# A change to a kernel

A Trainium2 kernel in raw Bass. Each change is traced through the code before it is run; then its result is given, and at the end why.

## The inputs

From the reference program:

~~~python
D_MODEL = 1024
BATCH = 1
SEQ = 512
DEPTH = 2
N_MIXERS = 2
N_RET = (DEPTH + 1) // 2
N_S5 = DEPTH // 2
RET_HEADS = 4
RET_DK = D_MODEL // RET_HEADS
RET_DV = 2 * RET_DK
RET_QK = RET_HEADS * RET_DK
RET_V = RET_HEADS * RET_DV
RET_PROJ = 2 * RET_QK + 2 * RET_V
RET_CHUNK = 128
ROPE_BASE = 10000.0
S5_GROUP = 16
S5_GROUPS = D_MODEL // S5_GROUP
S5_STATE = 64
DT_MIN = 1e-3
DT_MAX = 1e-1
D_FF = 2816
CONV_W = 3
EPS = 1e-6
GRID_W = 64
CTX_LEN = 256
N_FOURIER_GROUPS = 4
FOURIER_GROUP_DIM = D_MODEL // 8
FOURIER_WIDTH = N_FOURIER_GROUPS * FOURIER_GROUP_DIM
N_SGU_HEADS = 4
SGU_HEAD_DIM = D_MODEL // 8
SGU_WIDTH = N_SGU_HEADS * SGU_HEAD_DIM
CHUNK = 128
EVEN_IN_WIDTH = FOURIER_WIDTH + 2 * SGU_WIDTH
EVEN_OUT_WIDTH = FOURIER_WIDTH + SGU_WIDTH
NA_HEADS = 16
NA_HEAD_DIM = D_MODEL // NA_HEADS
WIN_H = 8
WIN_W = 16
N_MOD = 6
NEG_INF = -1e30
N_EVEN = (DEPTH + 1) // 2
N_ODD = DEPTH // 2
_drawn_inputs = setup_inputs
def setup_inputs(seed=0):
    out = dict(first_inputs(seed))
    for name, value in second_inputs(seed + 1).items():
        if name != "x":
            out[name + "_2"] = value
    return out
def setup_inputs(seed=0):
    import zlib
    import numpy as np
    out = dict(_drawn_inputs(seed))
    spreads = {}
    factors = {'s5_lam_re': 8.0,
     's5_c_im': 2.816,
     'ffn_conv_b': 5.138,
     'even_b_s_2': 3.402,
     'odd_q_g_2': 8.0,
     'odd_k_g_2': 8.0,
     'odd_rpb_2': 8.0,
     'ffn_conv_b_2': 8.0}
    for name, (base, spread) in spreads.items():
        noise = np.random.default_rng([zlib.crc32(name.encode()), seed]).standard_normal(out[name].shape)
        drawn = base * np.exp(spread * noise) if base else spread * noise
        out[name] = __import__('jax').numpy.asarray(drawn.astype(out[name].dtype))
    for name, factor in factors.items():
        out[name] = (out[name] * factor).astype(out[name].dtype)
    return out
~~~

## The kernel

This version passes the check below. Parts that the changes do not touch are left out, as marked.

~~~python
import math
from contextlib import ExitStack
import numpy as np
import concourse.bass as bass
from concourse import mybir
F = mybir.dt.float32
R = mybir.dt.float32r
B16 = mybir.dt.bfloat16
I32 = mybir.dt.int32
ALU = mybir.AluOpType
ACT = mybir.ActivationFunctionType
AX = mybir.AxisListType.X
P = 128
L = 512
# ... lines 15 to 41 left out
def ada_when(a):
    if a < 48:
        return 1 + (a - 16) * 3 // 2
    if a < 96:
# ... lines 46 to 52 stand in the diff
    SEQ.append(_a)
    WHEN.append(ada_when(_a))
    for _st, _at in (("ffn0", 44), ("s5", 84), ("ffn1", 106), ("evx", 130), ("ffn3", 191)):
        if _a == _at:
            SEQ += [(_st, _n) for _n in range(3)]
            WHEN += [WHEN[-1] + 3] * 3
ADA_AT = {}
# ... lines 60 to 66 stand in the diff
        return a // 48, i % 2, i // 2
    if i < 24:
        return a // 48, 2, i - 16
# ... lines 70 to 72 left out
class Signal:
# ... lines 74 to 77 left out
    def up(self, *names, by=1):
        self.n += by
        for name in names:
            self.at[name] = self.n
        return by
class Nothing:
    def then_inc(self, handle, by):
        return self
# ... lines 86 to 96 left out
    def wait_ge(self, signal, name):
        if self.e is not None:
            self.wait_own(signal, signal.at[name])
    def wait_own(self, signal, value):
        if self.e is not None and value > self.met.get(signal, 0):
            self.met[signal] = value
            self.e.wait_ge(signal.h, value)
# ... lines 104 to 107 left out
    def activation(self, out, in_, func, **k):
        return Nothing() if self.e is None else self.e.activation(out, in_, func, **k)
# ... lines 110 to 129 left out
    def dma_start(self, out, in_):
        return Nothing() if self.e is None else self.e.dma_start(out, in_)
# ... lines 132 to 143 left out
def build(nc, d):
    top = ExitStack()
    with top:
        n_tensors = [0]
        def sb(stack, name, shape, dt=F):
            n_tensors[0] += 1
            return stack.enter_context(nc.sbuf_tensor(f"{name}_{n_tensors[0]}", shape, dt))
        signals = []
        def sig(name):
            signals.append(Signal(top.enter_context(nc.semaphore(name))))
            return signals[-1]
        bk = [top.enter_context(nc.psum_tensor(f"bk{i}", [P, 512], F)) for i in range(8)]
        X = sb(top, "X", [P, 8, L])
# ... lines 157 to 160 left out
        HH = sb(top, "HH", [P, 8, L], R)
        with ExitStack() as sc:
            Yf = sb(sc, "Yf", [P, 8, L])
        HL = sb(top, "HL", [P, 8, L], R)
# ... lines 165 to 170 left out
        rest = sb(top, "rest", [P, 2, 1024], B16)
# ... lines 172 to 182 left out
        re, tb, f0, s5, f1, ev, ec, f2, c2, od, f3 = (Mem() for _ in range(11))
# ... lines 184 to 197 left out
        with ExitStack() as sc:
# ... lines 199 to 201 left out
            tb.ET, tb.CA = sb(sc, "ET", [P, 2, 4, 8, 16]), sb(sc, "CA", [P, 2, 4, 9, 16])
            tb.tp = sb(sc, "tp", [P, 4, 9, 16])
            tb.dd = sb(sc, "dd", [16, 2, 8, 16])
# ... lines 205 to 217 stand in the diff
        with ExitStack() as sc:
            CX = sb(sc, "CX", [P, 8, LC])
            with ExitStack() as s2:
# ... lines 221 to 236 left out
            with ExitStack() as s2:
# ... lines 238 to 243 left out
                od.BM = [rest[:, :, :].rearrange("p a b -> p (a b)").bitcast(F)[:, 0:896], cs[:, 2, 0:896]]
# ... lines 245 to 251 left out
        s5.tab += [t.rearrange("p (n a) l -> p n (a l)", n=2) for t in (HH[:, 4:8, :].bitcast(F), Yf[:, 4:8, :])]
# ... lines 253 to 259 left out
        E_d = nc.dram_tensor("E_d", (8, P, 1024), F, kind="Internal").ap()
        S_d = nc.dram_tensor("S_d", (len(LEADS), 1024), F, kind="Internal").ap()
        F_d = nc.dram_tensor("F_d", (P, 8, 1024), F, kind="Internal").ap()
        K_d = nc.dram_tensor("K_d", (16, 64, 240), F, kind="Internal").ap()
        M_d = nc.dram_tensor("M_d", (P, 64, 128), F, kind="Internal").ap()
        T_d = nc.dram_tensor("T_d", (P, 4, 1024), F, kind="Internal").ap()
        U_d = nc.dram_tensor("U_d", (1024, 8, 64), F, kind="Internal").ap()
        Y_d = nc.dram_tensor("Y_d", (1024, 8, 64), F, kind="Internal").ap()
        LEAD = {st: ((f1.gh, f1.gl) if st == "ffn1" else (f3.gh, f3.gl) if st == "ffn3" else (HH, HL)) + LEADS[st] for st in LEADS}
        def ret_halves(h):
            return (HH[:, 4:8, :], HL[:, 4:8, :]) if h == 3 else (re.oh, re.ol)
# ... lines 271 to 273 left out
        def lead_shift(st, m):
            n = 2 * list(LEADS).index(st) + m
# ... lines 276 to 282 left out
        def head_pair(who, m):
            if who == "q":
                return bk[[7, 5][m] if m < 2 else 6][:, :], od.Q[:, m % 2, :], wk[3 if m == 1 else 1][:, :], bk[7 if m == 0 else 6][:, 0:8], od.rq[:, m % 2, 0:8], od.Q[:, m % 2, :]
            if who == "k":
                return bk[7][:, :], wk[2][:, :], wk[3][:, :], bk[7][:, 0:8], od.rq[:, m % 2, 8:16], od.K[:, m % 2, :]
# ... lines 288 to 296 stand in the diff
        dve_wl, dve_evac, dve_half, dve_step = sig("dve_wl"), sig("dve_evac"), sig("dve_half"), sig("dve_step")
        dve_x, dve_mod = sig("dve_x"), sig("dve_mod")
        pool_step = sig("pool_step")
        in_raw = [sig(f"in_raw{i}") for i in range(NR)]
        in_ada, in_first, in_cond = [sig(f"in_ada{i}") for i in range(NA)], [sig(f"in_first{i}") for i in range(14)], [sig(f"in_cond{i}") for i in range(3)]
        in_pv, in_cst, in_x = sig("in_pv"), sig("in_cst"), [sig(f"in_x{i}") for i in range(2)]
        in_pos, in_bc, in_ctx = sig("in_pos"), sig("in_bc"), sig("in_ctx")
        in_decay = [sig(f"in_decay{i}") for i in range(2)]
        in_even, in_mask = [sig("in_evenx"), sig("in_evenc")], sig("in_mask")
# ... lines 306 to 314 stand in the diff
        def wait_mod(e, layer, part):
            e.wait_ge(dve_mod, (layer, part, 7))
        def ada_place(a):
# ... lines 318 to 320 left out
        def columns(o, i):
            return o.rearrange("p (b r c) -> p b r c", b=4, c=16), i.rearrange("p (r b c) -> p b r c", b=4, c=16)
        def pe_claim(e, b, freed):
            if b in e.bank:
                e.wait_ge(*e.bank[b])
            e.bank[b] = freed
# ... lines 327 to 335 left out
        def pe_gemm(e, name, n_out, nk, xh, xl, ready, t, banks, freed, fresh=False, first=0):
            m0 = first
            if fresh:
                m0 = first + 2
                u = e.unit + 1
                for m in range(2):
                    pe_claim(e, banks[first + m], freed(first + m))
# ... lines 343 to 357 left out
            for m in range(m0, n_out):
                b = banks[m % len(banks)]
                pe_claim(e, b, freed(m))
# ... lines 361 to 375 left out
        def pe_gemm_tok(e, name, n_tt, xh, xl, ready, banks, freed):
# ... lines 377 to 515 left out
        def pe_tables(e):
            for _ in range(15):
                yield True
            for bt in range(8):
                q0 = 4 * bt
                yield True
                for ri in range(2):
                    pe_claim(e, 5, (act_step, ("E", bt, ri)))
# ... lines 524 to 526 left out
                    i.then_inc(pe_side.h, pe_side.up(("E", bt, ri)))
                    yield True
                for hf in range(2):
                    b, rows = 5 - hf, slice(64 * hf, 64 * hf + 64)
                    pe_claim(e, b, (act_step, ("K", bt, hf)))
# ... lines 532 to 538 left out
        def pe_s5(e):
            def project(u):
                pe_gemm(e, ("u", u), 2, 8, lambda k: HH[:, k, :], lambda k: HL[:, k, :], pe_halves("s5"), L, [2 * (u % 2), 2 * (u % 2) + 1],
                        lambda m: (act_evac, ("u", 2 * u + m)), fresh=(u == 1))
            def states(qr):
                e.wait_ge(in_U[qr], "Ux")
                at, E = table("E", qr)
                for n in range(2):
                    e.wait_ge(in_tab[at + n], ("E", qr))
                for ri in range(2):
                    pe_claim(e, 4 + ri, (dve_evac, ("v", qr)))
                    for n in range(2):
                        for q in range(4):
                            for hf in range(2):
                                c0, c1 = ri * 512 + q * 128 + 64 * hf, 256 * n + 64 * q
                                i = e.matmul(bk[4 + ri][64 * hf:64 * hf + 64, c1:c1 + 64], E[:, n, c0:c0 + 64],
                                             s5.Ux[:, 16 * qr + 8 * n + 2 * q + hf, :], True, True)
                i.then_inc(pe_side.h, pe_side.up(("S", qr)))
            def past(qr):
                at, M = table("M", qr)
                for hf in range(2):
                    pe_claim(e, Y_BANK[qr] + hf, (act_evac, ("y", qr, hf)))
                for n in range(2):
                    e.wait_ge(in_tab[at + n], ("M", qr))
                    for gg in range(8):
                        c1 = 256 * n + 64 * (gg // 2)
                        i = e.matmul(bk[Y_BANK[qr] + gg % 2][:, c1:c1 + 64], M[:, n, gg * 128:gg * 128 + 128], s5.Ux[:, 16 * qr + 8 * n + gg, :], n == 0 and gg < 2, False)
                i.then_inc(pe_side.h, pe_side.up(("M", qr)))
            def out(qr):
                at, Ft = table("F", qr)
                e.wait_ge(dve_step, ("z", qr))
                for n in range(2):
                    e.wait_ge(in_tab[at + n], ("F", qr))
                    for q in range(4):
                        for ri in range(2):
                            for hf in range(2):
                                c0, c1, rows = (4 * ri + q) * 128, 256 * n + 64 * q, slice(64 * hf, 64 * hf + 64)
                                i = e.matmul(bk[Y_BANK[qr] + hf][:, c1:c1 + 64], Ft[rows, n, c0:c0 + 128], s5.z[rows, qr % 2, ri, 4 * n + q, :], False, n + ri == 2 and q == 3)
                                if n + ri == 2 and q == 3:
                                    i.then_inc(pe_side.h, pe_side.up(("F", qr, hf)))
            pe_lead(e, "s5", [("u", 0, m) for m in range(2)], lambda m: (act_evac, ("u", m)))
            project(1)
            project(2)
            project(3)
# ... lines 583 to 605 stand in the diff
                        ready(e, k)
                        c = slice(k * 128, k * 128 + 128)
                        e.matmul(bk[n][:, :], wh[(u + n) % NH][:, c], HH[:, k, :], k == 0, False)
                        e.matmul(bk[n][:, :], wh[(u + n) % NH][:, c], HL[:, k, :], False, False)
                        i = e.matmul(bk[n][:, :], wl[(u + n) % NH][:, c], HH[:, k, :], False, k == 7)
# ... lines 611 to 615 left out
            for m in range(1, 8):
                pe_gemm(e, ("glu", m), 2, 8, lambda k: HH[:, k, :], lambda k: HL[:, k, :], pe_halves("glu"), L,
                        [2 * (m % 2), 2 * (m % 2) + 1], freed(m), first=(m == 1))
        def pe_even(e, st, v, hh, hl, t):
# ... lines 620 to 629 left out
            def over_c(g):
                e.wait_ge(act_evac, (st, "fu", g))
                for tt in range(nt):
                    pe_claim(e, 4 + tt % 2, (act_evac, (st, "Ac", g, tt)))
                    e.matmul(bk[4 + tt % 2][:, 0:256], v.fT[:, g, tt * 128:tt * 128 + 128], v.dc[:, :], True, True
                             ).then_inc(pe_side.h, pe_side.up((st, "Ac", g, tt)))
            def over_l(g):
                pe_claim(e, g, (dve_evac, (st, "ob", g)))
# ... lines 638 to 647 left out
            for g in range(4):
                b = 4 + g % 2
                pe_claim(e, b, (dve_evac, (st, "ob", 4 + g)))
# ... lines 651 to 656 left out
        def pe_odd(e):
            xh, xl = lambda k: HH[:, k, :], lambda k: HL[:, k, :]
            x_ready, c_ready = pe_halves("odd"), pe_halves("odc")
# ... lines 660 to 776 left out
            def output(m, k):
# ... lines 778 to 787 left out
                if k == 7:
                    i.then_inc(pe_main.h, pe_main.up(("odd", "out", m), ("unit", u_out + m)))
# ... lines 790 to 882 left out
        def act_split(e):
# ... lines 884 to 888 left out
            e.activation(wh[u % NH][:, :], raw[u % NR][:, :], ACT.Copy).then_inc(act_wh.h, act_wh.up(u))
# ... lines 890 to 910 left out
        def act_ada_load(e, p):
            if p < len(SEQ):
                e.wait_ge(dve_mod, ("unit", p - NA))
# ... lines 914 to 922 left out
                e.dma_start(to, src).then_inc(s.h, s.up(p, by=16))
# ... lines 924 to 929 left out
        def act_square(e, st, src, j, t, after, direct=False):
# ... lines 931 to 938 left out
        def act_square_two(e, m):
            e.wait_ge(dve_x, ("ffn1", 1, m))
            for st, s, ring, gain in (("fin", ssq, wk[0:2], 1.0), ("evx", wk[4], wk[2:4], vec("fng", m))):
                if m >= 3:
                    e.wait_ge(pool_step, ("sq", st, m - 2))
                e.activation((ring[m % 2] if m else s)[:, :], X[:, m, :], ACT.Square, scale=gain).then_inc(act_step.h, act_step.up(("sq", st, m)))
        def act_lead(e, st, j):
# ... lines 946 to 951 left out
            e.activation(xh[:, j, :], X[:, j, :], ACT.Identity, scale=lead_scale(st, j)).then_inc(act_half.h, act_half.up(("l", st, j)))
        def act_first(e, st, names, evac):
# ... lines 954 to 963 left out
            for j in range(8):
# ... lines 965 to 967 left out
                e.activation(HH[:, j, :], wk[j % 4][:, :], ACT.Identity, bias=mod(ms, shift, j), scale=1.0).then_inc(act_half.h, act_half.up(("h", st, j)))
                if j in (3, 4):
                    m = j - 3
                    e.wait_ge(dve_step, ("fix", st, m))
                    e.wait_ge(dve_mod, ("lead", st, m))
# ... lines 973 to 986 left out
        def act_norm(e, st, t, ms, parts, dh, pace=1):
            for _ in range(pace - 1):
                yield True
            act_root(e, st, t)
            if st != "ret":
                wait_mod(e, LAYER_OF[ms], parts[0])
            yield True
            for j in range(8):
                e.wait_ge(dve_step, ("sc", st, j))
                e.activation(dh[:, j, :t], norm_ring(st, t)[j % 4], ACT.Identity, bias=mod(ms, parts[0], j), scale=1.0).then_inc(act_half.h, act_half.up(("h", st, j)))
                if j % 2:
                    for _ in range(pace):
                        yield True
        def act_halve(e, name, dst, src, after):
            for w in after:
                e.wait_ge(*w)
            e.activation(dst, src, ACT.Copy).then_inc(act_half.h, act_half.up(name))
        def act_ret(e):
            st = {}
            ra, rb, sqt, rstd = wk[0], wk[1], wk[2:4], wk[4]
            def project(h):
# ... lines 1008 to 1011 left out
                for tt in range(4):
# ... lines 1013 to 1015 left out
                    e.activation(re.vv[:, tt, :], bk[tt][:, :], ACT.Copy).then_inc(act_evac.h, act_evac.up(("v", h, tt)))
# ... lines 1017 to 1022 left out
            def attend(h):
                for j in range(4):
# ... lines 1025 to 1027 left out
                    e.activation(re.O[:, j, :], bk[j][:, :], ACT.Copy).then_inc(act_evac.h, act_evac.up(("o", h, j)))
# ... lines 1029 to 1085 left out
        def act_end(e, st, m, done):
            act_square(e, st, X, m, L, [(dve_x, done)])
            act_lead(e, st, m)
        def act_ffn(e, st, f, li, t, causal, nxt):
            for half in range(2):
                for jj in range(HALF):
# ... lines 1092 to 1111 left out
                    act_gemm(e, 2, 8, evac, fresh=(j == (st in LEAD)), soon=(st in ("ffn1", "ffn3")))
# ... lines 1113 to 1124 left out
        def act_tables(e):
# ... lines 1126 to 1134 left out
            for bt in range(8):
                yield True
                for ri in range(2):
                    e.wait_ge(pe_side, ("E", bt, ri))
                    if bt:
                        e.wait_ge(to_K[ri], bt - 1)
                    e.activation(tb.stg[:, ri, :], bk[5][:, :], ACT.Copy).then_inc(act_step.h, act_step.up(("E", bt, ri)))
                    yield True
                for hf in range(2):
                    e.wait_ge(pe_side, ("K", bt, hf))
                    e.wait_ge(to_E[hf], bt)
                    e.activation(tb.KT[hf], bk[5 - hf][0:16, :], ACT.Copy).then_inc(act_step.h, act_step.up(("K", bt, hf)))
                    yield True
# ... lines 1148 to 1159 stand in the diff
                    e.activation(s5.Yx[:, 16 * qr + hf:16 * qr + 16:2, :], bk[Y_BANK[qr] + hf][:, :].rearrange("p (g c) -> p g c", c=64), ACT.Copy
                                 ).then_inc(act_evac.h, act_evac.up(("y", qr, hf)))
            def halve(qr):
                for m in (2 * qr, 2 * qr + 1):
                    e.wait_ge(in_Y[qr], "Yf")
                    e.activation(s5.Yf[:, m, :], s5.Yf[:, m, :], ACT.Gelu_apprx_tanh).then_inc(act_step.h, act_step.up(("gelu", m)))
                    act_halve(e, ("h", "glu", m), HH[:, m, :], s5.Yf[:, m, :], [(act_step, ("gelu", m))])
# ... lines 1167 to 1197 left out
        def act_even(e, st, v, hh, t, nxt, src):
            nt = t // 128
            def evac(m):
                e.wait_ge(pe_main, (st, "fu", m))
                dst, f = (v.fT[:, m, :], ACT.Copy) if m < 4 else (v.U[:, m - 4, :], ACT.Gelu_apprx_tanh)
# ... lines 1203 to 1217 left out
            def over_c(g):
                for tt in range(nt):
# ... lines 1220 to 1224 left out
                    e.activation(v.Ac[:, g % 2, tt, :], bk[4 + tt % 2][:, 0:256], ACT.Copy).then_inc(act_evac.h, act_evac.up((st, "Ac", g, tt)))
# ... lines 1226 to 1234 left out
        def act_odd(e):
            def tile(who, m):
# ... lines 1237 to 1243 left out
                else:
# ... lines 1245 to 1247 left out
                    e.activation(to, bank, ACT.Copy).then_inc(act_step.h, act_step.up((who + "f", m)))
# ... lines 1249 to 1258 left out
            def values_of(hb, between):
# ... lines 1260 to 1262 left out
                for who, n, b0, dst in (("vt", 4, 0, od.Vt), ("vc", 2, 4, od.Vc)):
                    for tt in range(n):
                        e.wait_ge(pe_main, (who, hb, tt))
                        e.activation(dst[:, tt, hb * 512:hb * 512 + 512], bk[b0 + tt][:, :], ACT.Copy).then_inc(act_evac.h, act_evac.up((who, hb, tt)))
# ... lines 1267 to 1284 left out
            def turns(i):
# ... lines 1286 to 1288 left out
                e.activation(od.PT[i % 2][:, 0:512], bk[2 * (i % 2)][:, 0:512], ACT.Copy).then_inc(act_evac.h, act_evac.up(("pt", i)))
# ... lines 1290 to 1326 left out
            for m in range(3):
                enter(1 + m)
                act_end(e, "ffn3", m, ("odd", m))
                e.step()
            act_gemm(e, 8, 8, lambda m: act_end(e, "ffn3", m, ("odd", m)), first=3)
        def act_norm_ctx(e):
# ... lines 1333 to 1340 left out
            yield from act_norm(e, "evc", LC, 4, (0, 1), CH)
        def act_program(e):
# ... lines 1343 to 1346 left out
            for j in range(8):
                act_square(e, "ret", X, j, L, [(in_x[j // 4], "x")], direct=True)
            norm = act_norm(e, "ret", L, 0, (0, 1), HH)
# ... lines 1350 to 1360 left out
            act_ffn(e, "ffn0", f0, 0, L, True, ("s5", X))
            e.drain(tables)
            act_s5(e)
            act_ffn(e, "ffn1", f1, 1, L, True, ("evx", X))
            cn = act_norm_ctx(e)
            e.side.append(cn)
            act_even(e, "evx", ev, HH, L, "fx2", X)
            e.drain(cn)
            xn = act_norm(e, "fx2", L, 2, (3, 4), HH)
            e.side.append(xn)
            act_even(e, "evc", ec, CH, LC, "fc2", CX)
            e.drain(xn)
            cn = act_norm(e, "fc2", LC, 4, (3, 4), CH)
# ... lines 1374 to 1380 stand in the diff
            e.side.append(act_norm(e, "odc", LC, 5, (0, 1), od.CH))
            act_odd(e)
            act_ffn(e, "ffn3", f3, 3, L, False, None)
# ... lines 1384 to 1393 left out
        def dve_split(e):
# ... lines 1395 to 1397 left out
            e.tensor_tensor(wl[u % NH][:, :], raw[u % NR][:, :], wh[u % NH][:, :].bitcast(F), ALU.subtract).then_inc(dve_wl.h, dve_wl.up(u))
# ... lines 1399 to 1417 left out
        def dve_bias(e):
            for layer in range(4):
                for part in (1, 4):
                    b = vec(f"adab{layer}", 8 * part, 8)
                    if layer < 2:
                        e.tensor_scalar(b, b, 1.0, None, ALU.add).then_inc(dve_mod.h, dve_mod.up("bias"))
                    else:
                        gain = vec(("n1g" if part == 1 else "n2g") + str(layer - 2), 0, 8)
                        e.scalar_tensor_tensor(b, b, 1.0, gain, ALU.add, ALU.mult).then_inc(dve_mod.h, dve_mod.up("bias"))
        def dve_ada_unit(e, p):
# ... lines 1428 to 1434 left out
            e.wait_ge(dve_mod, "bias")
            for ms, ci in SETS[layer]:
                e.wait_ge(act_step, ("cond", ci))
                if dve_mod.n >= dve_mod.at.get("bias", 0) + 2:
                    e.wait_own(dve_mod, dve_mod.n - 1)
                gain = vec(("n1g" if part == 1 else "n2g") + str(layer - 2), j) if layer >= 2 and part in (1, 4) else 1.0
                e.tensor_tensor_reduce(rest[:, dve_mod.n % 2, :], r, cs[:, ci, :], gain, vec(f"adab{layer}", 8 * part + j),
                                       ALU.mult, ALU.add, mod(ms, part, j)).then_inc(dve_mod.h, dve_mod.up(("unit", p), (layer, part, j)))
        def dve_lead_unit(e, p, st, n):
# ... lines 1444 to 1449 left out
            e.wait_own(dve_mod, dve_mod.n - 1)
            e.tensor_tensor_reduce(rest[:, dve_mod.n % 2, :], r, row, 1.0, 0.0, ALU.mult, ALU.add, lead_shift(st, n - 1)
                                   ).then_inc(dve_mod.h, dve_mod.up(("unit", p), ("unit", p - n), ("lead", st, n - 1)))
# ... lines 1453 to 1468 left out
        def dve_first(e, st, names, evac):
            _, _, ms, (shift, _) = LEAD[st]
            def scaled(j):
                e.wait_ge(dve_step, ("rs", st))
                e.scalar_tensor_tensor(wk[j % 4][:, :], X[:, j, :], lead_scale(st, j), wk[4][:, :], ALU.mult, ALU.mult).then_inc(dve_step.h, dve_step.up(("sc", st, j)))
# ... lines 1474 to 1501 left out
        def dve_final(e):
# ... lines 1503 to 1507 left out
            for j in range(8):
                if j % 3 == 0:
                    yield True
                e.scalar_tensor_tensor(X[:, j, :], X[:, j, :], vec("fng", j), wk[3][:, :], ALU.mult, ALU.mult).then_inc(dve_x.h, dve_x.up(("fin", j)))
        def dve_norm(e, st, src, t, ms, parts, dh, dl, view=None, pace=1):
            for _ in range(pace - 1):
                yield True
            ring = norm_ring(st, t)
            def scaled(j):
                e.wait_ge(dve_step, ("rs", st))
                o, x, r = ring[j % 4], src[:, j, :t], wk[4][:, :t]
                if st == "ret":
                    e.wait_ge(dve_mod, (0, 1, j))
                if view is not None:
                    (ov, xv), (_, rv) = view(o, x), view(o, r)
                    e.tensor_tensor(ov, xv, rv, ALU.mult).then_inc(dve_step.h, dve_step.up())
                    e.wait_own(dve_step, dve_step.n)
                    e.tensor_scalar(o, o, mod(ms, parts[1], j), None, ALU.mult).then_inc(dve_step.h, dve_step.up(("sc", st, j)))
                    return
                e.scalar_tensor_tensor(o, x, mod(ms, parts[1], j), r, ALU.mult, ALU.mult).then_inc(dve_step.h, dve_step.up(("sc", st, j)))
            if st != "ret":
                wait_mod(e, LAYER_OF[ms], parts[1])
                wait_mod(e, LAYER_OF[ms], parts[0])
            dve_rs(e, st, t)
            scaled(0)
            if st == "ret":
                dve_split(e)
                dve_split(e)
            yield True
            for j in range(8):
                if j < 7:
                    if st == "ret" and j >= 2:
                        dve_ada_unit(e, 2 * j + 2)
                        dve_ada_unit(e, 2 * j + 3)
                    scaled(j + 1)
                if st == "ret" and j == 6:
                    dve_split(e)
                e.wait_ge(act_half, ("h", st, j))
                e.scalar_tensor_tensor(dl[:, j, :t], ring[j % 4], mod(ms, parts[0], j), dh[:, j, :t].bitcast(F), ALU.add, ALU.subtract
                                       ).then_inc(dve_half.h, dve_half.up(("h", st, j)))
                if j % 2:
                    for _ in range(pace):
                        yield True
        def dve_low(e, name, dl, src, dh):
            e.wait_ge(act_half, name)
            e.tensor_tensor(dl, src, dh.bitcast(F), ALU.subtract).then_inc(dve_half.h, dve_half.up(name))
        def dve_add(e, name, src, X_, m, t, b, ms, part, before=None):
# ... lines 1555 to 1580 left out
        def dve_ret(e):
# ... lines 1582 to 1588 left out
                        def up(i):
                            return dve_step.h, dve_step.up(("rot", h, w, i))
# ... lines 1591 to 1616 left out
            def tail(h):
# ... lines 1618 to 1636 left out
                def low(j):
                    oh, ol = ret_halves(h)
                    if h:
                        e.wait_ge(pe_main, ("ret", h - 1, 7) if h < 3 else ("g", 3, 3))
                    dve_low(e, ("o", h, j), ol[:, j, :], re.O[:, j, :], oh[:, j, :])
# ... lines 1642 to 1694 left out
                        e.tensor_tensor(pr, tm, ps[:, :t], ALU.mult).then_inc(dve_evac.h, dve_evac.up((st, "up", j, 1)))
# ... lines 1696 to 1711 left out
        def dve_tables(e):
            z = lambda i: tb.sp[:, i, :]
            lr, li = vec("lre", 0, 32), vec("lim", 0, 32)
            def up(*names):
                return dve_step.h, dve_step.up(*names)
# ... lines 1717 to 1804 left out
            for to, by in ((tb.lo, None), (tb.hi, tb.lo)):
                if by is not None:
                    own()
                    turn(by, 7, A8[:, 1, :], A8[:, 2, :], A8[:, 1, :], A8[:, 2, :])
# ... lines 1809 to 1815 left out
        def dve_s5(e):
            def states(qr):
                co, si = (s5.T[:, qr % 2, n, :, :] for n in range(2))
                w = [t[:, :].rearrange("p (q c) -> p q c", c=64) for t in wk[0:4]]
                vr, vi = (bk[4 + ri][:, :].rearrange("p (q c) -> p q c", c=64) for ri in range(2))
                def up(*names):
# ... lines 1822 to 1827 stand in the diff
                e.tensor_tensor(w[2], vi, co, ALU.mult).then_inc(*up())
                e.tensor_tensor(w[3], vr, si, ALU.mult).then_inc(dve_evac.h, dve_evac.up(("v", qr)))
                e.wait_ge(dve_step, ("p", qr, 0))
                e.tensor_tensor(s5.v[:, 0, :, :], w[0], w[1], ALU.add).then_inc(*up(("r", qr)))
                e.wait_ge(dve_evac, ("v", qr))
                e.tensor_tensor(s5.v[:, 1, :, :], w[2], w[3], ALU.subtract).then_inc(*up(("i", qr)))
                e.wait_ge(pool_step, ("rho", qr))
                for ri in range(2):
                    e.wait_ge(dve_step, ("ri"[ri], qr))
                    row = s5.v[:, ri, :, :].rearrange("p q c -> p (q c)")
                    e.tensor_tensor_scan(row, s5.rho[:, qr % 2, :, :].rearrange("p q c -> p (q c)"), row, 0.0, ALU.mult, ALU.add).then_inc(*up(("scan", qr, ri)))
                sr, si_, c, s_ = s5.v[:, 0, :, 0:63], s5.v[:, 1, :, 0:63], co[:, :, 0:63], si[:, :, 0:63]
                x = [t[:, :, 0:63] for t in w]
                e.wait_ge(dve_step, ("scan", qr, 0))
                e.tensor_tensor(x[0], sr, c, ALU.mult).then_inc(*up())
                e.tensor_tensor(x[3], sr, s_, ALU.mult).then_inc(*up())
                e.wait_ge(dve_step, ("scan", qr, 1))
                e.tensor_tensor(x[1], si_, s_, ALU.mult).then_inc(*up(("p", qr, 1)))
                e.tensor_tensor(x[2], si_, c, ALU.mult).then_inc(*up(("p", qr, 2)))
                if qr >= 2:
                    e.wait_ge(pe_side, ("F", qr - 2, 1))
                e.wait_ge(pool_step, "z0")
                e.wait_ge(dve_step, ("p", qr, 1))
                e.tensor_tensor(s5.z[:, qr % 2, 0, :, 1:64], x[0], x[1], ALU.subtract).then_inc(*up())
                e.wait_ge(dve_step, ("p", qr, 2))
                e.tensor_tensor(s5.z[:, qr % 2, 1, :, 1:64], x[2], x[3], ALU.add).then_inc(*up(("z", qr)))
            def low(qr):
                for m in (2 * qr, 2 * qr + 1):
                    dve_low(e, ("h", "glu", m), HL[:, m, :], s5.Yf[:, m, :], HH[:, m, :])
            dve_first(e, "s5", [("u", 0, m) for m in range(2)], lambda m: None)
            for u in range(1, 4):
# ... lines 1859 to 1869 stand in the diff
                    s = wk[2 + m % 2]
                    e.wait_ge(pe_main, ("glu", m, 1))
                    e.wait_ge(act_evac, ("glu", m))
# ... lines 1873 to 1876 left out
                    xs = X[:, m, :].rearrange("p (c s) -> p s c", s=8)
                    e.tensor_tensor(xs, xs, s[:, :].rearrange("p (s c) -> p s c", s=8), ALU.add).then_inc(dve_x.h, dve_x.up(("s5", m)))
# ... lines 1879 to 1920 left out
        def dve_odd(e):
# ... lines 1922 to 1979 left out
            def low(m):
                dve_low(e, ("h", "ot", m), HL[:, m, :], od.OT[m][:, :], HH[:, m, :])
# ... lines 1982 to 1992 left out
            for p in range(32):
# ... lines 1994 to 2008 left out
                if p in (26, 27):
                    for j in range(3):
                        low(3 * (p - 26) + j)
                if p == 30:
                    low(6)
# ... lines 2014 to 2025 left out
            low(7)
            def add(m):
                dve_add(e, ("odd", m), ("odd", "out", m), X, m, L, OUT_BANK[m], 3, 2)
                dve_end(e, "ffn3", m, 8)
# ... lines 2030 to 2035 left out
        def dve_norm_ctx(e):
            for _ in range(8):
                yield True
            yield from dve_norm(e, "evc", CX, LC, 4, (0, 1), CH, CL)
        def dve_program(e):
# ... lines 2041 to 2051 left out
            e.drain(dve_norm(e, "ret", X, L, 0, (0, 1), HH, HL))
# ... lines 2053 to 2055 left out
            dve_ffn(e, "ffn0", f0, 0, 0, X, L, True, "s5")
            e.drain(tables)
            dve_s5(e)
            dve_ffn(e, "ffn1", f1, 1, 1, X, L, True, "evx")
            cn = dve_norm_ctx(e)
            e.side.append(cn)
            dve_even(e, "evx", ev, HH, HL, X, L, 2)
            e.drain(cn)
            xn = dve_norm(e, "fx2", X, L, 2, (3, 4), HH, HL)
            e.side.append(xn)
            dve_even(e, "evc", ec, CH, CL, CX, LC, 4)
            e.drain(xn)
            cn = dve_norm(e, "fc2", CX, LC, 4, (3, 4), CH, CL)
# ... lines 2069 to 2075 stand in the diff
            e.side.append(dve_norm(e, "odc", CX, LC, 5, (0, 1), od.CH, od.CL))
            dve_odd(e)
            dve_ffn(e, "ffn3", f3, 3, 3, X, L, False)
        def pool_square(e, st, t):
# ... lines 2080 to 2086 left out
        def pool_shift(e, st):
            ms, (part, _) = LEADS[st]
            wait_mod(e, LAYER_OF[ms], part)
            e.dma_start(S_d[list(LEADS).index(st)].rearrange("(p j) -> p j", j=8), mods[:, ms, 8 * part:8 * part + 8]).then_inc(to_S.h, to_S.up(st, by=16))
        def pool_cond(e, k):
            e.dma_start(cs[:, k, :], d["cond"][k].partition_broadcast(P)).then_inc(in_cond[k].h, in_cond[k].up("cond", by=16))
        def pool_decay(e, h):
            e.dma_start(re.D[:, h % 2, :], d["decay"][:, h, :]).then_inc(in_decay[h % 2].h, in_decay[h % 2].up(h, by=16))
        def pool_ret(e):
            for h in range(4):
                if h == 2:
                    pool_shift(e, "ffn0")
# ... lines 2099 to 2101 left out
                for j in range(1, 4):
# ... lines 2103 to 2105 left out
                    elif h:
# ... lines 2107 to 2114 left out
        def pool_tables(e):
            def up(*names):
                return pool_step.h, pool_step.up(*names)
# ... lines 2118 to 2120 left out
            e.dma_start(tb.bc[:, :, :, :], d["s5bc"]).then_inc(in_bc.h, in_bc.up("bc", by=16))
# ... lines 2122 to 2124 left out
            for bt in range(8):
                e.dma_start(K_d[:, 8 * bt:8 * bt + 8, 0:112], zero.rearrange("p (g n) -> p g n", n=112)).then_inc(to_zero.h, to_zero.up("zero", by=16))
# ... lines 2127 to 2158 left out
            def first_powers(bt):
                if bt:
                    e.wait_ge(pe_side, ("E", bt - 1, 1))
                powers(tb.ET, 8, slice(7, None, -1), br, bi, 4 * bt, False, ("ET", bt))
            first_powers(0)
            for bt in range(8):
                if bt >= 2:
                    own()
                e.dma_start(tb.dd[:, bt % 2, :, :], d["ddiag"][:, 8 * bt:8 * bt + 8, :]).then_inc(in_dd[bt % 2].h, in_dd[bt % 2].up(bt, by=16))
# ... lines 2168 to 2172 left out
                e.dma_start(F_d[:, bt, :].rearrange("p (a n) -> p a n", n=128), tb.CA[:, :, :, 1:9, :].rearrange("p r q k i -> p (r q) (k i)")
                            ).then_inc(to_F.h, to_F.up(bt, by=16))
                for ri in range(2):
                    e.wait_ge(act_step, ("E", bt, ri))
                    e.dma_start(E_d[bt, :, ri * 512:ri * 512 + 512], tb.stg[:, ri, :]).then_inc(to_E[ri].h, to_E[ri].up(bt, by=16))
# ... lines 2178 to 2185 left out
                for hf in range(2):
# ... lines 2187 to 2190 left out
                    e.dma_start(K_d[:, 8 * bt + hf:8 * bt + 8:2, 112:240], K).then_inc(to_K[hf].h, to_K[hf].up(bt, by=16))
            pool_shift(e, "ffn1")
            e.wait_ge(to_K[0], 7)
            e.wait_ge(to_K[1], 7)
            for s in range(8):
                e.dma_start(M_d[16 * s:16 * s + 16, :, :], K_d[:, :, 112 - 16 * s:240 - 16 * s]).then_inc(to_M.h, to_M.up("M", by=16))
            thi, tlo = (tb.bc[:, 2 + n, :, :].rearrange("p (a b) i -> p a (b i)", a=2).rearrange("p a (q k) -> p a q k", k=8) for n in range(2))
            e.wait_ge(pool_step, "moved")
            for qr in range(4):
# ... lines 2200 to 2206 left out
                elif qr == 0:
                    e.wait_ge(pe_side, ("E", 7, 1))
# ... lines 2209 to 2222 left out
                e.dma_start(T_d[:, qr, :], T[:, 0:1024]).then_inc(to_T[qr % 2].h, to_T[qr % 2].up(qr, by=16))
                for j in ((1,), (2,), (3, 4), (5, 6))[qr]:
                    pool_square_tile(e, "s5", ssq, norm_ring("s5", L), j, L)
            for n in range(2):
# ... lines 2227 to 2233 stand in the diff
            def load_turn(qr):
                s = in_T[qr % 2]
                e.dma_start(s5.T[:, qr % 2, :, :, :].rearrange("p a q c -> p (a q c)"), T_d[:, qr, :]).then_inc(s.h, s.up(("T", qr), by=16))
                e.wait_own(pool_step, pool_step.n)
# ... lines 2238 to 2244 stand in the diff
            e.wait_ge(dve_x, ("ffn0", 1, 7))
            e.wait_ge(to_F, 7)
            e.wait_ge(to_E[0], 7)
# ... lines 2248 to 2257 left out
            store_y(e, 0, 0)
            e.wait_ge(dve_step, ("z", 1))
            load_turn(3)
            for qr in range(1, 4):
                store_y(e, qr, 0)
        def pool_even_tables(e, v, t, s):
            e.dma_start(v.dl[:, :, :, :], d[f"dft{t}"]).then_inc(s.h, s.up(by=16))
            if v is ev:
                e.dma_start(v.wsT, d["wsT"]).then_inc(s.h, s.up(by=16))
                e.dma_start(v.bsr, d["bs"]).then_inc(s.h, s.up(by=16))
            e.dma_start(v.dc[:, :], d["dftc"]).then_inc(s.h, s.up("tables", by=16))
        def pool_odd(e):
# ... lines 2270 to 2275 left out
            def fetch(h):
                e.dma_start(od.Bh[h % 2], d["rpb"][:, h, :]).then_inc(in_bias[h % 2].h, in_bias[h % 2].up(h, by=16))
# ... lines 2278 to 2288 left out
            e.dma_start(od.MK, d["mask"]).then_inc(in_mask.h, in_mask.up("mask", by=16))
# ... lines 2290 to 2300 left out
        def pool_program(e):
            e.dma_start(re.posi[:, :], d["pos"].partition_broadcast(P)).then_inc(in_pos.h, in_pos.up("pos", by=16))
# ... lines 2303 to 2313 left out
            pool_shift(e, "evx")
# ... lines 2315 to 2318 left out
            e.dma_start(CX[:, :, :], d["ctx"]).then_inc(in_ctx.h, in_ctx.up("ctx", by=16))
            pool_even_tables(e, ev, L, in_even[0])
            pool_square(e, "evc", LC)
            pool_square(e, "fx2", L)
            e.wait_ge(pe_main, ("evx", "out", 7))
            pool_even_tables(e, ec, LC, in_even[1])
            pool_square(e, "fc2", LC)
            pool_square(e, "odd", L)
            pool_shift(e, "ffn3")
            pool_square(e, "odc", LC)
            pool_odd(e)
            pool_square(e, "ffn3", L)
        def sync_ada(e, a):
            to, s = ada_place(a)
            e.dma_start(to, d["ada"][a]).then_inc(s.h, s.up(a, by=16))
        def sync_weights(e, u):
            if u >= NR:
                e.wait_ge(act_wh, u - NR)
                e.wait_ge(dve_wl, u - NR)
            e.dma_start(raw[u % NR][:, :], d["wts"][PLAN[u]]).then_inc(in_raw[u % NR].h, in_raw[u % NR].up(u, by=16))
        def sync_x(e, n):
# ... lines 2340 to 2355 stand in the diff
            at, _ = table(kind, qr)
            for n in range(2):
                bt = 2 * qr + n
# ... lines 2359 to 2388 stand in the diff
            e.dma_start(pv[:, :], d["pv"]).then_inc(in_pv.h, in_pv.up("pv", by=16))
            e.dma_start(cst[:, :], d["cst"]).then_inc(in_cst.h, in_cst.up("cst", by=16))
            for n in range(2):
                sync_x(e, n)
            for a in range(17):
                sync_ada(e, a)
                if a in (3, 5, 9, 12):
                    sync_weights(e, (3, 5, 9, 12).index(a))
# ... lines 2397 to 2401 left out
            for m in range(8):
                e.wait_ge(dve_x, ("ffn3", 1, m))
                e.dma_start(d["out"][:, m, :], X[:, m, :]).then_inc(out_sem.h, out_sem.up("out", by=16))
# ... lines 2405 to 2566 left out
~~~

## The check

Each version is built for the chip and then run in the instruction-level simulator with its race detector on. The run must end, and the outputs must be finite and agree with the reference within bounds. A version can fail by a data race, a semaphore race, a deadlock, NaN or inf, wrong values, a read of memory that it has not written, or a refusal by the build. The simulator fills memory that was never written with NaN and refuses most reads of bytes that still belong to an earlier tile.

## Change 1, to the kernel above

~~~diff
--- before.py
+++ after.py
@@ -46,7 +46,7 @@
         return 49 + (a - 48) * 3 // 2 if a < 53 else 62 + (a - 53) * 13 // 9
     if a < 144:
         return 122 + (a - 96) * 15 // 8
-    return 214 + (a - 144) * 3
+    return 214 + (a - 144) * 7 // 3
 LEADS = {"ffn0": (0, (3, 4)), "s5": (1, (0, 1)), "ffn1": (1, (3, 4)), "evx": (2, (0, 1)), "ffn3": (3, (3, 4))}
 SEQ, WHEN = [], []
 for _a in range(192):
@@ -60,7 +60,8 @@
 for _p in range(16, len(SEQ)):
     WHEN[_p] = max(WHEN[_p], WHEN[_p - 1], WHEN[_p - NA] + 2)
     ADA_AT.setdefault(WHEN[_p], []).append(_p)
-TABLES = [("E", 0), ("M", 0), ("E", 1), ("F", 0), ("M", 1), ("E", 2), ("F", 1), ("M", 2), ("E", 3), ("F", 2), ("M", 3), ("F", 3)]
+TABLES = [("E", 0), ("M", 0), ("E", 1), ("M", 1), ("F", 0), ("E", 2), ("M", 2), ("F", 1), ("E", 3), ("M", 3), ("F", 2), ("F", 3)]
+TABLE_AT = [0, 1, 2, 3, 4, 5, 0, 1, 2, 3, 4, 0]
 def ada_part(a):
     i = a % 48
     if i < 16:
@@ -205,13 +206,13 @@
             tb.stg = sb(sc, "stg", [P, 2, 512])
             f0.gh, f0.gl = sb(sc, "gh", [P, HALF, L], R), sb(sc, "gl", [P, HALF, L], R)
         with ExitStack() as sc:
-            s5.uS = sb(sc, "uS", [P, 4, 8, 64])
+            s5.uS = sb(sc, "uS", [P, 2, 8, 64])
             s5.Ux = sb(sc, "Ux", [P, 64, 64])
             s5.Yx, s5.Yf = s5.Ux, Yf
-            s5.tab = [sb(sc, "tab", [P, 2, 1024]) for _ in range(3)]
+            s5.tab = [sb(sc, "tab", [P, 2, 1024]) for _ in range(4)]
             s5.T = sb(sc, "T", [P, 2, 2, 8, 64])
             s5.rho = sb(sc, "rho", [P, 2, 8, 64])
-            s5.v = sb(sc, "v", [P, 2, 8, 64])
+            s5.v = rest[:, :, :].rearrange("p a b -> p (a b)").bitcast(F).rearrange("p (a q c) -> p a q c", a=2, q=8)
             s5.z = sb(sc, "z", [P, 2, 2, 8, 64])
         with ExitStack() as sc:
             f1.gh, f1.gl = sb(sc, "gh", [P, HALF, L], R), sb(sc, "gl", [P, HALF, L], R)
@@ -288,9 +289,9 @@
             b = bk[5 if m else 6]
             return b[:, 0:LC], wk[4][:, 0:LC], wk[4][:, LC:L], b[:, 0:4], od.rq[:, m % 2, 16:20], od.Kc[:, m % 2, :]
         def table(kind, qr):
-            i = TABLES.index((kind, qr)) % 5
+            i = TABLE_AT[TABLES.index((kind, qr))]
             return 2 * i, s5.tab[i]
-        Y_BANK = [6, 2, 6, 4]
+        Y_BANK = [6, 2, 6, 2]
         OUT_BANK = [7, 6, 5, 3, 0, 1, 2, 3]
         pe_main, pe_norm, pe_side = sig("pe_main"), sig("pe_norm"), sig("pe_side")
         act_wh, act_evac, act_half, act_step = sig("act_wh"), sig("act_evac"), sig("act_half"), sig("act_step")
@@ -306,9 +307,9 @@
         in_bias = [sig(f"in_bias{i}") for i in range(2)]
         to_E, to_F, to_K, to_M = [sig(f"to_E{i}") for i in range(2)], sig("to_F"), [sig(f"to_K{i}") for i in range(2)], sig("to_M")
         to_zero = sig("to_zero")
-        in_tab, in_T = [sig(f"in_tab{i}") for i in range(10)], [sig(f"in_T{i}") for i in range(2)]
+        in_tab, in_T = [sig(f"in_tab{i}") for i in range(12)], [sig(f"in_T{i}") for i in range(2)]
         to_T, in_dd = [sig(f"to_T{i}") for i in range(2)], [sig(f"in_dd{i}") for i in range(2)]
-        to_U, in_U = [sig(f"to_U{i}") for i in range(4)], [sig(f"in_U{i}") for i in range(4)]
+        to_U, in_U = [sig(f"to_U{i}") for i in range(8)], [sig(f"in_U{i}") for i in range(4)]
         to_Y, in_Y = [[sig(f"to_Y{i}{w}") for i in range(4)] for w in "ab"], [sig(f"in_Y{i}") for i in range(4)]
         to_S = sig("to_S")
         out_sem = sig("out_sem")
@@ -583,23 +584,22 @@
             states(0)
             past(0)
             states(1)
+            past(1)
             out(0)
-            past(1)
             states(2)
+            past(2)
             out(1)
-            past(2)
             states(3)
+            past(3)
             out(2)
-            past(3)
             out(3)
             def freed(m):
                 return lambda w: (act_evac, ("glu", m)) if w == 0 else (dve_evac, ("glu", m))
             ready, u = pe_halves("glu"), e.unit + 1
-            for n in range(3):
-                pe_claim(e, n, freed(n // 2)(n % 2))
             for k0 in range(0, 8, 2):
                 for n in range(3):
                     if k0 == 0:
+                        pe_claim(e, n, freed(n // 2)(n % 2))
                         e.wait_ge(act_wh, u + n)
                         e.wait_ge(dve_wl, u + n)
                     for k in (k0, k0 + 1):
@@ -1148,12 +1148,12 @@
         def act_s5(e):
             def evac(m):
                 e.wait_ge(pe_main, ("u", m // 2, m % 2))
-                if m >= 4:
-                    e.wait_ge(to_U[m // 2 - 2], "u")
-                e.activation(s5.uS[:, m % 4, :, :].rearrange("p s c -> p c s"), bk[m % 4][:, :].rearrange("p (c s) -> p c s", s=8), ACT.Copy
+                if m >= 2:
+                    e.wait_ge(to_U[m - 2], "u")
+                e.activation(s5.uS[:, m % 2, :, :].rearrange("p s c -> p c s"), bk[m % 4][:, :].rearrange("p (c s) -> p c s", s=8), ACT.Copy
                              ).then_inc(act_evac.h, act_evac.up(("u", m)))
                 e.wait_ge(act_evac, ("u", m))
-                e.dma_start(U_d[128 * m:128 * m + 128, :, :], s5.uS[:, m % 4, :, :]).then_inc(to_U[m // 2].h, to_U[m // 2].up("u", by=16))
+                e.dma_start(U_d[128 * m:128 * m + 128, :, :], s5.uS[:, m % 2, :, :]).then_inc(to_U[m].h, to_U[m].up("u", by=16))
             def result(qr):
                 for hf in range(2):
                     e.wait_ge(pe_side, ("F", qr, hf))
@@ -1374,7 +1374,7 @@
             e.side.append(cn)
             act_ffn(e, "fx2", f2, 2, L, False, ("odd", X))
             e.drain(cn)
-            xn = act_norm(e, "odd", L, 3, (0, 1), HH, 6)
+            xn = act_norm(e, "odd", L, 3, (0, 1), HH, 10)
             e.side.append(xn)
             act_ffn(e, "fc2", c2, 2, LC, False, ("odc", CX))
             e.drain(xn)
@@ -1822,6 +1822,7 @@
                     return dve_step.h, dve_step.up(*names)
                 e.wait_ge(pe_side, ("S", qr))
                 e.wait_ge(in_T[qr % 2], ("T", qr))
+                e.wait_own(dve_mod, dve_mod.n)
                 e.wait_own(dve_step, dve_step.n)
                 e.tensor_tensor(w[0], vr, co, ALU.mult).then_inc(*up())
                 e.tensor_tensor(w[1], vi, si, ALU.mult).then_inc(*up(("p", qr, 0)))
@@ -1859,11 +1860,9 @@
                 dve_gemm(e, 2, 8, lambda m: None, fresh=(u == 1))
             while e.split < e.unit + 4:
                 dve_split(e)
-            for qr in range(3):
+            for qr in range(4):
                 states(qr)
-            low(0)
-            states(3)
-            for qr in range(1, 4):
+            for qr in range(4):
                 low(qr)
             def evac(m, w):
                 if w:
@@ -2069,7 +2068,7 @@
             e.side.append(cn)
             dve_ffn(e, "fx2", f2, 2, 2, X, L, False)
             e.drain(cn)
-            xn = dve_norm(e, "odd", X, L, 3, (0, 1), HH, HL, columns, 6)
+            xn = dve_norm(e, "odd", X, L, 3, (0, 1), HH, HL, columns, 10)
             e.side.append(xn)
             dve_ffn(e, "fc2", c2, 2, 4, CX, LC, False)
             e.drain(xn)
@@ -2227,7 +2226,7 @@
                 e.wait_ge(to_T[n], 2 + n)
         def store_y(e, qr, w):
             e.wait_ge(act_evac, ("y", qr, 1))
-            for s in range(4 * w, 4 * w + 4):
+            for s in range(8) if qr < 3 else range(4 * w, 4 * w + 4):
                 e.dma_start(Y_d[256 * qr:256 * qr + 256, s, :].rearrange("(g i) c -> i g c", i=16),
                             s5.Yx[16 * s:16 * s + 16, 16 * qr:16 * qr + 16, :]).then_inc(to_Y[w][qr].h, to_Y[w][qr].up("y", by=16))
         def pool_s5(e):
@@ -2238,7 +2237,8 @@
                 e.tensor_copy(s5.rho[:, qr % 2, :, 1:64], A8[:, 0, 8 * qr:8 * qr + 8].unsqueeze(2).to_broadcast([P, 8, 63])
                               ).then_inc(pool_step.h, pool_step.up(("rho", qr)))
             def fetch_u(qr):
-                e.wait_ge(to_U[qr], "u")
+                for m in (2 * qr, 2 * qr + 1):
+                    e.wait_ge(to_U[m], "u")
                 for s in range(8):
                     e.dma_start(s5.Ux[16 * s:16 * s + 16, 16 * qr:16 * qr + 16, :],
                                 U_d[256 * qr:256 * qr + 256, s, :].rearrange("(g i) c -> i g c", i=16)).then_inc(in_U[qr].h, in_U[qr].up("Ux", by=16))
@@ -2340,16 +2340,16 @@
             e.dma_start(X[:, 4 * n:4 * n + 4, :], d["x"][:, 4 * n:4 * n + 4, :]).then_inc(in_x[n].h, in_x[n].up("x", by=16))
         def sync_table(e, i):
             kind, qr = TABLES[i]
-            if i < 3:
+            if i < 4:
                 e.wait_ge(dve_x, ("ffn0", 1, 7))
                 for n in range(2):
                     e.wait_ge(to_T[n], 2 + n)
                     e.wait_ge(to_E[n], 7)
                 e.wait_ge(to_F, 7)
-            elif i < 5:
+            elif i < 6:
                 e.wait_ge(pe_main, ("u", 3, 1))
             else:
-                was = TABLES[i - 5]
+                was = [TABLES[n] for n in range(i) if TABLE_AT[n] == TABLE_AT[i]][-1]
                 e.wait_ge(pe_side, (*was, 1) if was[0] == "F" else ("S", was[1]) if was[0] == "E" else was)
             if kind == "M":
                 e.wait_ge(to_M, "M")
@@ -2359,30 +2359,23 @@
                 src = E_d[bt] if kind == "E" else F_d[:, bt, :] if kind == "F" else M_d[:, 8 * bt:8 * bt + 8, :].rearrange("p g n -> p (g n)")
                 e.dma_start(s5.tab[at // 2][:, n, :], src).then_inc(in_tab[at + n].h, in_tab[at + n].up((kind, qr), by=16))
         def sync_fetch_y(e, qr):
-            for w in range(2):
+            for w in range(2 if qr == 3 else 1):
                 e.wait_ge(to_Y[w][qr], "y")
             e.wait_ge(pe_side, ("F", qr, 1))
             e.dma_start(s5.Yf[:, 2 * qr:2 * qr + 2, :], Y_d[256 * qr:256 * qr + 256].rearrange("(m p) s c -> p m (s c)", p=128)
                         ).then_inc(in_Y[qr].h, in_Y[qr].up("Yf", by=16))
         def sync_s5(e, u):
             if u == U_S5 + 3:
-                for i in range(3):
+                for i in range(4):
                     sync_table(e, i)
             if u == U_S5 + 13:
-                for i in (3, 4, 5):
+                for i in (4, 5, 6):
                     sync_table(e, i)
             if u == U_S5 + 14:
-                for i in (6, 7, 8):
+                for i in range(7, 12):
                     sync_table(e, i)
-                store_y(e, 0, 1)
-                for i in (9, 10):
-                    sync_table(e, i)
-                sync_fetch_y(e, 0)
-                sync_table(e, 11)
-                store_y(e, 1, 1)
-                sync_fetch_y(e, 1)
-                store_y(e, 2, 1)
-                sync_fetch_y(e, 2)
+                for qr in range(3):
+                    sync_fetch_y(e, qr)
                 store_y(e, 3, 1)
                 sync_fetch_y(e, 3)
         def sync_program(e):
~~~

### Trace

1. The hunks, in order.
 - `ada_when`: from a=144 the slope goes from 3 to 7/3 units.
 - `TABLES` is reordered and `TABLE_AT` added.
 - `uS` goes to 2 slots, `tab` to 4 buffers, and `s5.v` becomes a view of `rest`.
 - `table` indexes through `TABLE_AT`; `Y_BANK` is [6,2,6,2].
 - `in_tab` has 12 semaphores, `to_U` 8.
 - The PE runs each `past` before `out`; the glu claims move inside the loop.
 - ACT `evac` uses m%2 and one `to_U` per m.
 - The odd norm's pace goes from 6 to 10 on ACT and DVE.
 - DVE `states` adds a wait on `dve_mod`; `low(0)` moves after `states(3)`.
 - `store_y` does 8 stores for qr<3; `fetch_u` waits for two semaphores; the sync queue's table loads and fetches are reordered.

2. Space in the s5 scope, per partition. `uS` falls from 8192 to 4096 bytes, `tab` gains 8192, and `v` gives back 4096. The net is 0. Six more semaphores on roughly 120 visible ones stay below the 256 on the core, of which some are reserved. `rest` is 2·1024 bf16 = 4096 bytes, which is 1024 fp32 = 2·8·64, so the view has the right size.

3. Does `v` in `rest` race with the ada dumps into `rest[:, dve_mod.n % 2, :]`? Each `states` waits for `dve_mod.n` before writing. No gemm runs between the four calls. The last reads of `v` end at ("p",3,2), which DVE waits for before the second `z` write. Later dumps follow that. Ordered.

4. Table slots. E0@0, M0@1, E1@2, M1@3, F0@4 (HH 4:8), E2@5 (Yf 4:8), M2@0, F1@1, E3@2, M3@3, F2@4, F3@0. The reuse waits are M2 on S0, F1 on M0, E3 on S1, M3 on M1, F2 on ("F",0,1) and F3 on M2. `was` takes the last earlier entry of the slot, so each is right. Slots 4 and 5 wait for ("u",3,1), the last projection's read of HH and HL. `halve(2)` writes HH 4 and 5 only after `in_Y[2]`, whose fetch waits for ("F",2,1). E2 in Yf was read long before that fetch.

5. Banks. `past(1)` claims 2 and 3 and waits for ("u",6) and ("u",7). `past(2)` claims 6 and 7 and waits for y 0, produced after `out(0)`, which is earlier on the PE. `past(3)` waits for y 1, after `out(1)`. Glu n=2 claims bank 2 and waits for ("y",3,0), after `out(3)`. The first two `past` matmuls clear the two banks' bits, and the other columns then overwrite, as the Trainium skill's PSUM page states. No collision or cycle appears.

6. Sync order. Table 11 waits for `past(2)`, which needs y 0, E2 and M2 but no `in_Y`. So `halve(0)`, wherever it sits after `result(0)`, gets its fetch. `fetch_y(0..2)` wait for `to_Y[0]` at 128, all eight Pool stores. qr=3 waits for both halves. No cycle.

7. `uS`: evac(2) waits for `to_U[0]`, evac(3) for `to_U[1]`, and evac(7) for `to_U[5]`. Each slot's DMA read has completed before the rewrite. `fetch_u` waits for both m.

8. The ada schedule. SEQ has 192 ada entries plus 15 lead entries. The ffn3 entries follow a=191, at p=204, 205 and 206. a=189 is p=201 (12 lead entries precede it).
 - Old: WHEN[201] = 214+135 = 349 and WHEN[204] = 355+3 = 358.
 - New: WHEN[201] = 214+105 = 319 and WHEN[204] = 323+3 = 326.

9. NA is not printed. `in_first` has 14 semaphores and the sync queue preloads 17, which fits NA=3. `act_ada_load(e, p)` waits for ("unit", p-NA), and WHEN[p] is at least WHEN[p-NA]+2, so the load goes out soon after unit p-NA. Entry 204 would be loaded by ACT near unit 319, and in any case before its use at 326.

10. What does that load need? The ffn3 lead uses the shift row in `S_d`, which `pool_shift(e, "ffn3")` writes and signals with `to_S`. The wait itself lies in left-out lines 914-922, yet the row cannot be fetched in order without it. On Pool, `pool_shift(e, "ffn3")` stands after `pool_square(e, "odd", L)`. That call needs the squares of X after fx2's last addition, made in ACT's `act_ffn(e, "fx2", ..., ("odd", X))`.

11. Where does fx2 end? Units of 128x1024 weights: ret 48+16 = 64; ffn0 44+22 = 66, to 130; s5 8+16 = 24, to 154; ffn1 to 220; evx 12+8 = 20, to 240; evc to 260; fx2 to 326; fc2 to 392. Check against `ada_when`: layer 2 ends at 210, before 220, and the ffn1 lead loads near 137, after `pool_tables` must have ended at 130. The counts agree with the placement of the other leads.

12. Old load, near 349: inside fc2, with the odd squares of fx2 already made. New load, near 319 to 325: fx2's last down units are still ahead in ACT's own stream. ACT would wait for `to_S`. Pool waits for the odd squares. Those need ACT's later `wh` casts and squares. The ScalarE queue is strict FIFO, so nothing later on ACT can pass. That is a cycle.

13. Could the wait be met otherwise? The run of mods parts 3 and 4 of layer 3 ends at a=183, WHEN 305, so DVE is no obstacle. Only Pool's position blocks, and the diff does not move `pool_shift`. A larger NA makes the load earlier still.

14. The pace of 10 only spreads the odd norm through fc2. Its mods (parts 0 and 1, to a=159) are ready at 249. Harmless.

15. Weighing: the s5 rework closes at every printed line, its riskiest access being `v` in `rest`, closed by `e.wait_own(dve_mod, dve_mod.n)`. The shortened ada schedule pulls the ffn3 shift-row load ahead of the end of fx2, while Pool writes that row only after fx2. The forecast is a deadlock of ACT and Pool. The remaining doubt is the unprinted body of `act_ada_load` and the exact unit of the load.

Verdict before the run: it deadlocks (chance of passing: 35 in 100).

### Result

The version deadlocked.

~~~text
DeadlockException: Deadlock detected!
simulate(): machine quiescent with 6 timeline(s) still parked — deadlock:
  Core 0: ACT waits for PL, PL waits for ACT.
  Core 0: ACT is stuck at I-9396 (DMACopy, kernel.py:132): to_S (Sem201) is 64 and must be >= 80. PL I-11465 (DMACopy, kernel.py:132) would add 16, but comes 6 instructions after I-11456, where PL is stuck.
  Core 0: PL is stuck at I-11456 (EventSemaphore, just before kernel.py:112): act_step (Sem106) is 168 and must be >= 169. ACT I-9402 (Activation, kernel.py:110) would add 1, but comes 4 instructions after I-9396, where ACT is stuck; 160 more instructions would add to it.
  Core 0: SP is stuck at I-1102 (EventSemaphore, just before kernel.py:132): act_wh (Sem103) is 323 and must be >= 324. ACT I-9399 (Activation, kernel.py:110) would add 1, but comes 2 instructions after I-9396, where ACT is stuck; 166 more instructions would add to it.
  Core 0: DVE is stuck at I-5011 (TensorTensor, kernel.py:112): act_wh (Sem103) is 323 and must be >= 324. ACT I-9399 (Activation, kernel.py:110) would add 1, but comes 2 instructions after I-9396, where ACT is stuck; 166 more instructions would add to it.
  Core 0: PE is stuck at I-21601 (EventSemaphore, just before kernel.py:106): act_wh (Sem103) is 323 and must be >= 324. ACT I-9399 (Activation, kernel.py:110) would add 1, but comes 2 instructions after I-9396, where ACT is stuck; 166 more instructions would add to it.
~~~

## Trying a fix

Steps 10 to 12 found it. ACT I-9396 needs `to_S` at 80 and has 64, four shifts; PL I-11465 adds the fifth but stands behind I-11456, which needs `act_step` 169 from ACT I-9402. The `7 // 3` slope advanced ACT's load, so the shift must precede the odd squares.

~~~diff
--- before.py
+++ after.py
@@ -2324,6 +2324,6 @@
             pool_even_tables(e, ec, LC, in_even[1])
             pool_square(e, "fc2", LC)
+            pool_shift(e, "ffn3")
             pool_square(e, "odd", L)
-            pool_shift(e, "ffn3")
             pool_square(e, "odc", LC)
             pool_odd(e)
~~~

Step 13 places layer 3's part 3 by unit 305, before the load near 319 and likely before fx2's squares. Pool then waits only on `dve_mod`, so the row no longer depends on ACT's later squares. The count of `to_S` and all storage stay the same. The risks are the unprinted unit loops and a later fault in the odd norm's pace or the s5 values that the deadlock hid; passing is likely. Chance of passing: 85 in 100.

The patched version passed the check.

The pass confirms that the fifth shift row needed only to leave Pool before the odd squares; it also shows no fault in the odd norm's pace or the s5 values. The patched version was not run on a chip. The swap cures the cycle and keeps the whole change. Against "the shift must precede the odd squares": a later `WHEN` for p=201, after whose unit ACT issues the load of entry 204, is another place, at the price of part of the earlier schedule. The forecast's unit 305 rests on left-out lines of `ada_part`.

## Why change 1 failed

The deciding rule comes from the message and from program order in the code: a wait blocks everything behind it on its queue. The Trainium skill's PSUM page calls the ScalarE and GpSimdE queues strict FIFO.

Before the change the same Pool order was safe because the load came near unit 349, inside fc2, after the odd squares. A chip would likely hang too (not run).

The trace in hindsight. Steps 10 to 12 decided it. Step 2 is false in "roughly 120 visible": the printed `sig` calls give 90 plus NR plus NA before the six are added, and 96 plus NR plus NA with them. With `act_wh` at Sem103 and `to_S` at Sem201, numbered in order, NR + NA is 7, so the total goes from 97 to 103. `(3, 5, 9, 12).index(a)` fits NR=4, hence NA=3, which settles the doubt of step 9. Step 10's `to_S` wait rested on left-out lines; the message confirms it. The unit totals of step 11 and "ends at a=183" in step 13 also rested on lines not printed. `act_wh` stuck at 323 fits fx2 ending at 326. Step 13's "Only Pool's position blocks" pointed at the line that the patched version moves, and that version passes with the s5 rework in place.

To carry over. When a schedule change issues a waiting load earlier on an in-order queue, find the instruction that raises its semaphore, and check that everything ahead of it on its own queue needs nothing that follows the load.
